# A change to a kernel

A Trainium2 kernel in Tile. Each change is traced through the code before it is run; then its result is given, and at the end why.

## The inputs

From the reference program:

~~~python
D_MODEL = 1024
BATCH = 1
SEQ = 256
DEPTH = 2
HEAD_DIM = 64
A_HEADS = 4
A_CONFIGS = ((128, 1), (512, 4), (2048, 16))
B_HEADS = 4
B_KV_HEADS = 2
B_WINDOW = 128
ROPE_THETA = 150000.0
C_HEADS = 8
C_KV_HEADS = 2
CMP_BLOCK = 32
CMP_STRIDE = 16
CMP_HIDDEN = 256
SEL_BLOCK = 64
SEL_TOPK = 16
C_WINDOW = 512
BLOCK = 128
REL_BUCKETS = 32
REL_MAX_DIST = 2048
D_FF = 4 * D_MODEL
MIX_WIDTH = (A_HEADS + B_HEADS + C_HEADS) * HEAD_DIM
DN_ALPHA = (2 * DEPTH) ** 0.25
DN_BETA = (8 * DEPTH) ** -0.25
LN_EPS = 1e-5
NEG = -1e30
FORCE = 1e4
IN_WIDTHS = (
    A_HEADS * HEAD_DIM, A_HEADS * HEAD_DIM, A_HEADS * HEAD_DIM,
    B_HEADS * HEAD_DIM, B_KV_HEADS * HEAD_DIM, B_KV_HEADS * HEAD_DIM,
    C_HEADS * HEAD_DIM,
    C_KV_HEADS * HEAD_DIM, C_KV_HEADS * HEAD_DIM,
    C_KV_HEADS * HEAD_DIM, C_KV_HEADS * HEAD_DIM,
    C_KV_HEADS * HEAD_DIM, C_KV_HEADS * HEAD_DIM,
    C_HEADS * 3,
)
N_IN = sum(IN_WIDTHS)
_drawn_inputs = setup_inputs
def setup_inputs(seed: int = 0) -> dict:
    key = jax.random.key(seed)
    ks = jax.random.split(key, 16)
    f32 = jnp.float32
    nrm = lambda k, shape, s: jax.random.normal(k, shape, f32) * s
    return {
        "x": nrm(ks[0], (BATCH, SEQ, D_MODEL), 1.0),
        "c": nrm(ks[1], (BATCH, D_MODEL), 1.0),
        "positions": jnp.broadcast_to(jnp.arange(SEQ, dtype=jnp.int32), (BATCH, SEQ)),
        "w_in": nrm(ks[2], (DEPTH, D_MODEL, N_IN), D_MODEL ** -0.5),
        "w_out": nrm(ks[3], (DEPTH, MIX_WIDTH, D_MODEL), DN_BETA * MIX_WIDTH ** -0.5),
        "rel_bias": nrm(ks[4], (REL_BUCKETS, A_HEADS + C_HEADS), 0.2),
        "sinks": nrm(ks[5], (DEPTH, B_HEADS), 1.0),
        "cmp_pos": nrm(ks[6], (DEPTH, 2, CMP_BLOCK, HEAD_DIM), 0.1),
        "cmp_w1": nrm(ks[7], (DEPTH, 2, CMP_BLOCK * HEAD_DIM, CMP_HIDDEN), (CMP_BLOCK * HEAD_DIM) ** -0.5),
        "cmp_w2": nrm(ks[8], (DEPTH, 2, CMP_HIDDEN, HEAD_DIM), CMP_HIDDEN ** -0.5),
        "mlp_w1": nrm(ks[9], (DEPTH, D_MODEL, D_FF), D_MODEL ** -0.5),
        "mlp_w2": nrm(ks[10], (DEPTH, D_FF, D_MODEL), DN_BETA * D_FF ** -0.5),
        "ada_w": nrm(ks[11], (DEPTH, D_MODEL, 6 * D_MODEL), 0.1 * D_MODEL ** -0.5),
        "ada_b": nrm(ks[12], (DEPTH, 6 * D_MODEL), 0.01),
        "ln_g": 1.0 + nrm(ks[13], (DEPTH, 2, D_MODEL), 0.02),
        "ln_b": nrm(ks[14], (DEPTH, 2, D_MODEL), 0.02),
    }
def setup_inputs(seed=0):
    import zlib
    import numpy as np
    out = dict(_drawn_inputs(seed))
    spreads = {}
    factors = {'rel_bias': 4.184, 'sinks': 8.0, 'cmp_pos': 5.082, 'ada_b': 4.644}
    for name, (base, spread) in spreads.items():
        noise = np.random.default_rng([zlib.crc32(name.encode()), seed]).standard_normal(out[name].shape)
        drawn = base * np.exp(spread * noise) if base else spread * noise
        out[name] = __import__('jax').numpy.asarray(drawn.astype(out[name].dtype))
    for name, factor in factors.items():
        out[name] = (out[name] * factor).astype(out[name].dtype)
    return out
~~~

## The kernel

This version passes the check below. Parts that the changes do not touch are left out, as marked.

~~~python
import math
from contextlib import ExitStack
import numpy as np
import concourse.bass as bass
import concourse.tile as tile
from concourse import mybir
from concourse._compat import with_exitstack
F32 = mybir.dt.float32
F32R = mybir.dt.float32r
I32 = mybir.dt.int32
AF = mybir.ActivationFunctionType
OP = mybir.AluOpType
AX = mybir.AxisListType
PSUM = bass.MemoryType.PSUM
DRAM = bass.MemoryType.DRAM
S, D, DEPTH, FF, N_IN = 256, 1024, 2, 4096, 2584
KC = D // 128
NCMP = 15
BIG = 1e30
LN_EPS = 1e-5
RT2 = math.sqrt(2.0)
GELU_C = math.sqrt(2.0 / math.pi)
NTOE = 384
AT = (4, 2, 6, 4, 5, 5)
GROUPS = ((0, 4, 0), (4, 8, 32))
_c = lambda o, n=64: list(range(o, o + n))
T_TILES = (
    [_c(1792, 128), _c(1920, 128), _c(2048, 128), _c(2304, 128)]
# ... lines 29 to 32 left out
VC_COLS = _c(2176, 128) + _c(2432, 128) + _c(2560, 24)
VAB_COLS = _c(512, 256) + _c(1152, 128)
NVC, NVAB = len(VC_COLS), len(VAB_COLS)
_FIRST = [c for t in T_TILES[:10] for c in t] + VC_COLS
NFIRST = len(_FIRST)
_LATE = [("t10", 0, 8, T_TILES[10]), ("vab0", 0, 4, VAB_COLS), ("vab1", 4, 4, VAB_COLS),
         ("t11", 0, 8, T_TILES[11] + T_TILES[12]), ("t13", 0, 8, T_TILES[13] + T_TILES[14])]
CHUNKS = [[(f"k{k}", k, 1, _FIRST) for k in range(KC)] + _LATE,
          [("vc0", 0, 6, VC_COLS), ("vc1", 6, 2, VC_COLS)]
          + [(f"t{t}", 0, 8, T_TILES[t] + T_TILES[t + 1]) for t in (0, 2, 4, 6, 8)] + _LATE]
CHUNK_OFF = [{}, {}]
# ... lines 44 to 48 left out
W_IN_SIZE = _o
MIX_ROWS = ([r for g in range(4) for r in _c(512 + 64 * g) + _c(512 + 64 * (g + 4))]
            + [r for t in range(2) for r in _c(256 + 64 * t) + _c(256 + 64 * (t + 2))]
            + _c(0, 256))
ADA = {1: (1024, 1536, 0, 512), 2: (4096, 4608, 3072, 3584)}
GATE = {3: 2048, 4: 5120}
def _consts():
# ... lines 56 to 73 left out
    vmask = (i[:, None] // 16 == np.arange(8)[None, :]).astype(np.float32)
    return np.concatenate([ident, swap64, swap32, maskb, cmask, cval, frq, sgn, mhalf, sel, vmask], axis=1)
def _onehot():
    d = (NTOE - 1 - 127) - np.arange(NTOE) + 0
# ... lines 78 to 88 left out
    out[32, 0] = np.where(ok, a, BIG)
    return out
CO = dict(ident=0, swap64=128, swap32=256, maskb=384, cmask=640, cval=672, frq=704, sgn=705, mhalf=706, sel=707, vmask=739)
NCO = 747
# ... lines 93 to 97 left out
def trunk_kernel(ctx: ExitStack, tc: tile.TileContext, a):
    nc = tc.nc
    pool = lambda name, bufs=1, **k: ctx.enter_context(tc.tile_pool(name=name, bufs=bufs, **k))
    cst = pool("cst")
    big = pool("big")
    raw = pool("raw", 4)
    spl = pool("spl", 10)
    att = pool("att")
    sm = pool("sm", 3)
    ps = pool("ps", 2, space=PSUM)
    dr = pool("dr", space=DRAM)
    p1 = cst.tile([128, NP1], F32, name="p1")
    nc.sync.dma_start(p1, a["p1"])
    def rawload(src, n=2048):
        t = raw.tile([128, 2048], F32, name="raw", tag="raw")
        nc.sync.dma_start(t[:, :n], src)
        return t
    def flat(src, off, n):
        return bass.AP(tensor=src.tensor, offset=src.offset + off, ap=[[n, 128], [1, n]])
    co = cst.tile([128, NCO], F32, name="co")
    ident = co[:, 0:128]
    sw64, sw32 = co[:, 128:256], co[:, 256:384]
    cc = lambda k, n: co[:, CO[k]:CO[k] + n]
    p2 = cst.tile([128, NP2], F32, name="p2")
    pp = lambda k, o, n: p2[:, P2[k] + o:P2[k] + o + n]
    se = cst.tile([128, 3, KC], F32, name="se")
    cT = p1[:, 0:KC]
# ... lines 125 to 129 left out
    crep = cst.tile([128, KC, 32], F32, name="crep")
    nc.vector.tensor_copy(crep, se[:, 2][:, :, None].to_broadcast([128, KC, 32]))
    hT = big.tile([128, 2, KC, S], F32R, name="hT")
    ones = cst.tile([128, 32], F32, name="ones")
    nc.vector.memset(ones, 1.0)
    ROUND = {}
    def gemv_mm(gv, t, kc, j, cols, width, start, stop):
        nc.tensor.matmul(gv[32 * j:32 * j + 32, :width], crep[:, kc, :], t[:, cols:cols + width],
                         start=start, stop=stop, tile_position=(0, 32 * j), skip_group_check=True)
    def parts(t, n, eng=None):
        hi = spl.tile([128, 1024], F32R, name="whi", tag="w")[:, :n]
        lo = spl.tile([128, 1024], F32R, name="wlo", tag="w")[:, :n]
        nc.scalar.activation(hi, t, AF.Copy)
        (eng or nc.vector).tensor_tensor(lo, t, hi.bitcast(F32), op=OP.subtract)
        return hi, lo
    def split(t, rows, n):
        out = []
        for piece in pieces(t, rows, n, out):
            piece()
        return out
    def pieces(t, rows, n, out, step=None):
        step = step or 1024 // n
        def piece(i, k):
            def run(eng=None):
                hi, lo = parts(t[:, i * n:(i + k) * n], k * n, eng)
                out.extend((hi[:, j * n:(j + 1) * n], lo[:, j * n:(j + 1) * n]) for j in range(k))
            return run
        return [piece(i, min(step, rows - i)) for i in range(0, rows, step)]
    def gemv(l, r, dve=False, early=0):
        gate = r in GATE
        w = 256 if gate else 512
        nk = 2 if gate else 1
        if dve:
            acc = [att.tile([128, D], F32, name="qk", tag="qk", bufs=3) for _ in range(1 if gate else 2)]
        else:
            gv = ps.tile([128, 512], F32, name="gv", tag="pt")
        ahead = []
        for st in range(KC // nk):
            load = lambda i: rawload(a["adag"][l, r - 3, i] if gate else a["ada"][l, r - 1, i])
            if st == 0 and early:
                ahead += [load(i) for i in range(early)]
                yield
            t = ahead[st] if st < len(ahead) else load(st)
            for k in range(nk):
                kc = st * nk + k
                if dve:
                    for i, ac in enumerate(acc):
                        src = t[:, (k + i) * D:(k + i + 1) * D]
                        if kc == 0:
# ... lines 179 to 185 left out
        if dve:
            gv = ps.tile([128, 512], F32, name="gv", tag="pt")
            for j in range(4):
                nc.tensor.matmul(gv[32 * j:32 * j + 32, :w], ones,
                                 acc[j * w // D][:, j * w % D:j * w % D + w], start=True, stop=True,
                                 tile_position=(0, 32 * j), skip_group_check=True)
        rs = u2("rs")
        nc.scalar.activation(rs[:, :w], gv[:, :w], AF.Copy)
        if gate:
# ... lines 195 to 199 left out
            gd = dr.tile([4, 256], F32, name=f"gd{l}{r}")
            nc.sync.dma_start(gd, rs[0:128:32, :256])
            G = big.tile([128, D], F32, name="G")
            nc.sync.dma_start(G, bass.AP(tensor=gd.tensor, offset=gd.offset, ap=[[0, 128], [1, D]]))
            ROUND[l, r] = G
            return
        tp = ps.tile([128, 4, 128], F32, name="tp", tag="pt")
        for i in range(4):
            nc.tensor.transpose(tp[:, i, :], rs[:, i * 128:(i + 1) * 128], ident)
        md = sm.tile([128, 4, 4], F32, name="md")
        ab = {(0, 2): 0, (1, 1): 1, (1, 2): 2}[l, r]
        nc.vector.tensor_tensor(md, tp[:, :, 0:128:32],
                                pp("ab", 16 * ab, 16).rearrange("p (i j) -> p i j", i=4), op=OP.add)
        sb = sm.tile([128, 2, 4, 2], F32, name="sb", bufs=3)
# ... lines 214 to 220 left out
    def filler(k):
        for _ in range(k):
            while fill:
                try:
                    next(fill[0])
                    break
                except StopIteration:
                    fill.pop(0)
    def first_h(kc):
        gv = ps.tile([128, 512], F32, name="gv", tag="pt")
# ... lines 231 to 238 left out
        md = sm.tile([128, 2], F32, name="md0")
# ... lines 240 to 246 left out
        nc.scalar.activation(hT[:, 0, kc], h32, AF.Copy)
        nc.vector.tensor_tensor(hT[:, 1, kc], h32, hT[:, 0, kc].bitcast(F32), op=OP.subtract)
    def first_chunk(kc, prs, vs):
        off, _, n = CHUNK_OFF[0][f"k{kc}"]
# ... lines 251 to 264 left out
    def wchunk(l, name):
        off, nk, n = CHUNK_OFF[l][name]
        t = rawload(flat(a["w_in"][l], off, nk * n), nk * n)
        return split(t, nk, n)
    def t_pair(w, n=2):
        o = ps.tile([128, n, S], F32, name="mm", tag="mm")
        for i in range(n):
            c = slice(i * 128, (i + 1) * 128)
            for kc in range(KC):
                hi, lo = w[kc]
                nc.tensor.matmul(o[:, i], hi[:, c], hT[:, 0, kc], start=kc == 0, stop=False, skip_group_check=True)
                nc.tensor.matmul(o[:, i], hi[:, c], hT[:, 1, kc], start=False, stop=False, skip_group_check=True)
                nc.tensor.matmul(o[:, i], lo[:, c], hT[:, 0, kc], start=False, stop=kc == KC - 1,
                                 skip_group_check=True)
        return o
    def v_mm(o, b, kc, hi, lo):
        t = slice(b * 128, (b + 1) * 128)
        nc.tensor.matmul(o, hT[:, 0, kc, t], hi, start=kc == 0, stop=False)
        nc.tensor.matmul(o, hT[:, 0, kc, t], lo, start=False, stop=False)
        nc.tensor.matmul(o, hT[:, 1, kc, t], hi, start=False, stop=kc == KC - 1)
    def v_tile(ws, b, n):
        o = ps.tile([128, n], F32, name="mmv", tag="mm")
        t = slice(b * 128, (b + 1) * 128)
        for x_, w_ in ((0, 0), (1, 0), (0, 1)):
            for kc in range(KC):
                nc.tensor.matmul(o, hT[:, x_, kc, t], ws[kc][w_], start=kc == 0 and x_ + w_ == 0,
                                 stop=kc == KC - 1 and w_ == 1)
        return o
    class Norm:
        def __init__(self, b, halves, G, lnb):
            self.b, self.halves, self.G, self.lnb = b, halves, G, lnb
            self.r = new_P().rearrange("p g k -> p (g k)")
            self.st = sm.tile([128, 2, 6], F32, name="st")
        def half(self, h):
            self.times(h)
            self.sums(h)
            self.spread(h)
        def times(self, h):
            self.tmp = u2("tmp")
            nc.vector.tensor_tensor(self.tmp, self.halves[h], self.G[:, h * 512:(h + 1) * 512], op=OP.mult)
        def sums(self, h):
            s = slice(h * 512, (h + 1) * 512)
            nc.vector.scalar_tensor_tensor(self.r[:, s], x[:, self.b, s], RT2, self.tmp, op0=OP.mult, op1=OP.add)
        def spread(self, h):
            nc.vector.bn_stats(self.st[:, h], self.r[:, h * 512:(h + 1) * 512])
        def stats(self):
            mv = self.mv = sm.tile([128, 2], F32, name="mv")
            nc.vector.bn_aggr(mv, self.st)
            ve = self.ve = sm.tile([128, 3], F32, name="ve")
            nc.vector.tensor_scalar(ve[:, 0:1], mv[:, 1:2], LN_EPS, None, op0=OP.add)
            nc.gpsimd.tensor_tensor(ve[:, 1:2], ve[:, 0:1], cc("mhalf", 1), op=OP.pow)
        def scaled(self):
            r, mv, ve = self.r, self.mv, self.ve
            nc.vector.scalar_tensor_tensor(ve[:, 2:3], mv[:, 0:1], -1.0, ve[:, 1:2], op0=OP.mult, op1=OP.mult)
            nc.scalar.activation(r[:, 512:], r[:, 512:], AF.Identity, bias=ve[:, 2:3], scale=ve[:, 1:2])
            nc.vector.tensor_scalar(r[:, :512], r[:, :512], mv[:, 0:1], ve[:, 1:2], op0=OP.subtract, op1=OP.mult)
        def keep(self, eng):
            for h in range(2):
                s = slice(h * 512, (h + 1) * 512)
                eng.tensor_tensor(x[:, self.b, s], self.r[:, s], self.lnb[:, 0, s], op=OP.mult)
                eng.tensor_tensor(x[:, self.b, s], x[:, self.b, s], self.lnb[:, 1, s], op=OP.add)
        def store(self):
            for h in range(2):
                s = slice(h * 512, (h + 1) * 512)
                nc.sync.dma_start(a["out"][0, self.b * 128:(self.b + 1) * 128, s], x[:, self.b, s])
    def load_ln(l, s):
        t = big.tile([128, 2, D], F32, name="lnb", bufs=1)
        for i, k in enumerate(("ln_g", "ln_b")):
            src = a[k]
            nc.sync.dma_start(t[:, i], bass.AP(tensor=src.tensor, offset=src.offset + (2 * l + s) * D,
                                               ap=[[0, 128], [1, D]]))
        return t
    class MakeH:
        def __init__(self, b, r, sb):
            self.t, self.r, self.sb = slice(b * 128, (b + 1) * 128), r, sb
            self.h32, self.tp = [None, None], [None, None]
        def turn(self, jj):
            tp = self.tp[jj] = ps.tile([128, 4, 128], F32, name="tp", tag="pt")
            for i in range(4):
                nc.tensor.transpose(tp[:, i, :], self.r[:, (jj * 4 + i) * 128:(jj * 4 + i + 1) * 128], ident)
        def modulate(self, jj):
            tp, sb = self.tp[jj], self.sb
            h3 = self.h32[jj] = u2("h32").rearrange("p (k t) -> p k t", k=4)
            for i in range(4):
                s_, b_ = sb[:, 0, i, jj:jj + 1], sb[:, 1, i, jj:jj + 1]
                if jj:
                    nc.scalar.activation(h3[:, i], tp[:, i], AF.Identity, bias=b_, scale=s_)
                else:
                    nc.vector.tensor_scalar(h3[:, i], tp[:, i], s_, b_, op0=OP.mult, op1=OP.add)
        def high(self, jj):
            nc.scalar.activation(hT[:, 0, jj * 4:jj * 4 + 4, self.t], self.h32[jj], AF.Copy)
        def low(self, jj):
            ks = slice(jj * 4, jj * 4 + 4)
            return nc.vector.tensor_tensor(hT[:, 1, ks, self.t], self.h32[jj], hT[:, 0, ks, self.t].bitcast(F32),
                                    op=OP.subtract)
    def transition(products, accs, G, lnb, rnd, before, work):
        N = [Norm(b, accs[b], G, lnb) for b in range(2)]
        H = [MakeH(b, N[b].r, ROUND[rnd]) for b in range(2)]
        E = mybir.EngineType
        with tc.manual_schedule(engines={E.DVE, E.Activation, E.Pool}):
            before[0]()
            for h in range(2):
                products(0, (h,))
                N[0].half(h)
            N[0].stats()
            before[1](nc.gpsimd)
            before[2](nc.gpsimd)
            N[0].scaled()
            for jj in range(2):
                H[0].turn(jj)
            products(1, (0, 1))
            H[0].modulate(0)
            H[0].modulate(1)
            N[1].times(0)
            H[0].high(0)
            H[0].high(1)
            for p in before[3:]:
                p(nc.gpsimd)
            H[0].low(0)
            N[1].sums(0)
            H[0].low(1)
            N[1].spread(0)
            N[1].half(1)
            N[1].stats()
            work[0](0)
            N[1].scaled()
            work[1](0)
            for jj in range(2):
                H[1].turn(jj)
            H[1].modulate(0)
            H[1].modulate(1)
            H[1].high(0)
            H[1].high(1)
            H[1].low(0)
            end = H[1].low(1)
            for b in range(2):
                N[b].keep(nc.gpsimd)
            for w in work:
                w(1)
        return end.ins
    bias = cst.tile([128, 12, 256], F32, name="bias")
    cosT = cst.tile([128, S], F32, name="cosT")
    sinT = cst.tile([128, S], F32, name="sinT")
    flip = cst.tile([128, 128], F32, name="flip")
    def bias_rows():
        oh = new_P().rearrange("p g k -> p (g k)")[:33, :2 * NTOE].rearrange("p (g n) -> p g n", g=2)
        nc.sync.dma_start(oh, a["oh"])
        nc.sync.dma_start(flip, a["flip"])
        rb = cst.tile([33, 64], F32, name="rb")
        nc.vector.memset(rb, 1.0)
        for h0, n, c in GROUPS:
            nc.sync.dma_start(rb[0:32, c:c + n], a["rel_bias"][:, h0:h0 + n])
        o = ps.tile([128, 512], F32, name="bt", tag="pt")
        for g, (h0, n, c) in enumerate(GROUPS):
            nc.tensor.matmul(o[c:c + 32, :NTOE], rb[:, c:c + 32], oh[:, g, :], start=True, stop=True,
                             tile_position=(0, c), skip_group_check=True)
        v = u2("bv")[:64, :NTOE]
        nc.vector.tensor_copy(v, o[:64, :NTOE])
        out = []
        for g, (h0, n, c) in enumerate(GROUPS):
            d = dr.tile([8, NTOE], F32, name=f"bd{g}")
            nc.gpsimd.dma_start(d[:n], v[c:c + n])
            out.append(d)
        return out
    def bias_tables(bd):
        for g, h0, n in ((1, 4, 4), (1, 8, 4), (0, 0, 4)):
            d = bd[g]
            t = new_P().rearrange("p h k -> p (h k)")
            nc.gpsimd.dma_start(t.rearrange("p (h k) -> p h k", h=n),
                              bass.AP(tensor=d.tensor, offset=d.offset + (4 * NTOE if h0 == 8 else 0),
                                      ap=[[1, 128], [NTOE, n], [1, 256]]))
            for i in range(0, n, 2):
                o = ps.tile([128, 512], F32, name="bt", tag="pt")
                nc.tensor.matmul(o, flip, t[:, i * 256:(i + 2) * 256], start=True, stop=True)
                nc.vector.tensor_copy(bias[:, h0 + i:h0 + i + 2, :].rearrange("p h k -> p (h k)"), o)
                yield
    def rope_tables():
        pi32 = att.tile([128, S], I32, name="pi32", tag="pTc", bufs=2)
        src = a["positions"]
        nc.sync.dma_start(pi32, bass.AP(tensor=src.tensor, offset=src.offset, ap=[[0, 128], [1, S]]))
        t = new_P()
        an, k, f = t[:, 0], t[:, 1], t[:, 2]
        nc.vector.tensor_copy(an, pi32)
        nc.vector.tensor_scalar(an, an, cc("frq", 1), None, op0=OP.mult)
        magic = 1.5 * 2 ** 23
        nc.vector.tensor_scalar(k, an, 1.0 / (2 * math.pi), magic, op0=OP.mult, op1=OP.add)
        nc.vector.tensor_scalar(k, k, magic, None, op0=OP.subtract)
        c1 = 6.28125
        c2 = float(np.round((2 * math.pi - c1) * 2 ** 20) / 2 ** 20)
        c3 = 2 * math.pi - c1 - c2
        for c in (c1, c2, c3):
            nc.vector.scalar_tensor_tensor(an, k, -c, an, op0=OP.mult, op1=OP.add)
        nc.vector.scalar_tensor_tensor(f, an, -1.0, an, op0=OP.mult, op1=OP.max)
        nc.vector.tensor_scalar(f, f, -1.0, math.pi / 2, op0=OP.mult, op1=OP.add)
        nc.scalar.activation(cosT, f, AF.Sin)
        nc.vector.tensor_scalar(k, an, -1.0, math.pi, op0=OP.mult, op1=OP.add)
        nc.vector.tensor_tensor(f, an, k, op=OP.min)
        nc.vector.tensor_scalar(k, an, -1.0, -math.pi, op0=OP.mult, op1=OP.add)
        nc.vector.tensor_tensor(f, f, k, op=OP.max)
        nc.scalar.activation(sinT, f, AF.Sin)
        nc.vector.tensor_scalar(sinT, sinT, cc("sgn", 1), None, op0=OP.mult)
    def softmax_head(s, P, mask, init, negm, den):
        nc.vector.tensor_tensor_reduce(out=P, in0=s, in1=mask, scale=1.0, scalar=init,
                                       op0=OP.add, op1=OP.min, accum_out=negm)
        nc.scalar.activation(P, P, AF.Exp, bias=negm, scale=-1.0, accum_out=den)
    def scale_P(act, P, by):
        if act:
            nc.scalar.activation(P, P, AF.Copy, scale=by)
        else:
            nc.vector.tensor_scalar(P, P, by, None, op0=OP.mult)
    def transposed(P, kb):
        tp = ps.tile([128, 4, 128], F32, name="tp", tag="pt")
        for g in range(4):
            nc.tensor.transpose(tp[:, g, :], P[:, g, kb * 128:(kb + 1) * 128], ident)
        pT = u2("pT")
        nc.scalar.activation(pT, tp.rearrange("p g q -> p (g q)"), AF.Copy)
        return pT
    def u2(name):
        return att.tile([128, 512], F32, name=name, tag="u2", bufs=11)
    def new_P():
        return att.tile([128, 4, S], F32, name="P", bufs=4)
    def mixed(MX, chunk, n, src, cnt):
        for i in range(0, cnt, 2):
            m = MX[(chunk + i) // 2]
            hi = m[:, 0, :, n * 128:(n + 1) * 128]
            lo = m[:, 1, :, n * 128:(n + 1) * 128]
            s3 = src[:, i:i + 2]
            nc.scalar.activation(hi, s3, AF.Copy)
            nc.vector.tensor_tensor(lo, s3, hi.bitcast(F32), op=OP.subtract)
    def c_unit(C, n, gp, kv):
        nk = 128 * (n + 1)
        qs = slice(n * 128, (n + 1) * 128)
        hs = slice(64 * kv, 64 * kv + 64)
        if n not in C.acc:
            C.acc[n] = ps.tile([128, 4, 128], F32, name="acc", tag="acc")
        acc = C.acc[n].rearrange("p g q -> p (g q)")
        P = new_P()
        sx = sm.tile([128, 3, 2, 2], F32, name="sxt")
        for i in range(2):
            g = 2 * gp + i
            s = ps.tile([128, 2, nk], F32, name="s", tag="sc")
# ... lines 506 to 515 left out
        for kb in range(n + 1):
            pT = transposed(P, kb)
            for br in range(2):
                nc.tensor.matmul(acc[hs, 256 * gp:256 * gp + 256],
                                 C.vc[:, kb, 128 * br + 64 * kv:128 * br + 64 * kv + 64],
                                 pT[:, 256 * br:256 * br + 256],
                                 start=gp == 0 and br == 0 and kb == 0, stop=False, skip_group_check=True)
    def c_cmp(C, n):
        qs = slice(n * 128, (n + 1) * 128)
        sc = ps.tile([128, 4, 2, 16], F32, name="sc", tag="sc")
        for g in range(4):
            nc.tensor.matmul(sc[:, g], C.q[g][:, qs], KCT, start=True, stop=True)
        t = att.tile([128, 8, 16], F32, name="cs")
        bc = lambda v: v[:, None, :].to_broadcast([128, 8, NCMP])
        rc = lambda v: v[:, :, None].to_broadcast([128, 8, NCMP])
        mrow = cc("cmask", 32)[:, n * 16:n * 16 + NCMP]
        vrow = cc("cval", 32)[:, n * 16:n * 16 + NCMP]
        ct = t[:, :, :NCMP]
        sx = sm.tile([128, 3, 8], F32, name="sx")
        nc.vector.tensor_tensor(ct, sc.rearrange("p g k c -> p (g k) c")[:, :, :NCMP], bc(mrow), op=OP.add)
        nc.vector.tensor_reduce(sx[:, 0], ct, axis=AX.X, op=OP.min)
        nc.vector.tensor_tensor(ct, ct, rc(sx[:, 0]), op=OP.subtract)
        nc.scalar.activation(ct, ct, AF.Exp, scale=-1.0)
        nc.vector.tensor_tensor(ct, ct, bc(vrow), op=OP.mult)
# ... lines 540 to 546 left out
        tp = ps.tile([128, 4, 128], F32, name="tp", tag="pt")
        nc.tensor.transpose(tp[:, 0, :], PC.rearrange("p h c -> p (h c)"), ident)
        pTc = att.tile([128, 256], F32, name="pTc", tag="pTc", bufs=2)
        pTc = pTc[:, :128]
        nc.scalar.activation(pTc, tp[:, 0, :], AF.Copy)
        for g in range(4):
            nc.tensor.matmul(C.acc[n][:, g, :], C.vcr[:, g].rearrange("p k d -> p (k d)"), pTc,
                             start=False, stop=g == 3, skip_group_check=True)
        mixed(C.MX, 0, n, C.acc[n], 4)
    def attn_ab(n, which, q_of, k_of, vcols, vtok, MX, l):
        nk = 128 * (n + 1)
        qs = slice(n * 128, (n + 1) * 128)
        P = new_P()
        sx = sm.tile([128, 4, 4], F32, name="sxt2")
        for pr in range(2):
            s = ps.tile([128, 2, nk], F32, name="s", tag="sc")
# ... lines 563 to 579 left out
        acc = ps.tile([128, 2, 128], F32, name="acc2", tag="acc")
        if which == "b":
            for kb in range(n + 1):
                for kv in range(2):
                    nc.tensor.matmul(acc.rearrange("p g q -> p (g q)")[64 * kv:64 * kv + 64],
                                     vtok[:, kb, vcols + 64 * kv:vcols + 64 * kv + 64],
                                     pTs[kb][:, 256 * kv:256 * kv + 256], start=kb == 0, stop=kb == n,
                                     skip_group_check=True)
            mixed(MX, 4, n, acc, 2)
        else:
            for pr in range(2):
                for e in range(2):
                    h = 2 * pr + e
                    for kb in range(n + 1):
                        nc.tensor.matmul(acc[64 * e:64 * e + 64, pr, :],
                                         vtok[:, kb, vcols + 64 * h:vcols + 64 * h + 64],
                                         pTs[kb][:, 128 * h:128 * h + 128], start=kb == 0, stop=kb == n,
                                         skip_group_check=True)
            mixed(MX, 6, n, acc, 2)
    PC = cst.tile([128, 8, 16], F32, name="PC")
    nc.vector.memset(PC, 0.0)
    KCT = cst.tile([128, 2, 16], F32, name="KCT")
    nc.vector.memset(KCT, 0.0)
    nsink = [cst.tile([128, 4], F32, name=f"nsink{l}") for l in range(DEPTH)]
    def compress(l, ct, C):
        Fs = [u2("F").rearrange("p (c a b) -> p c a b", c=16, a=2) for _ in range(2)]
        v = att.tile([128, 4, 32], F32, name="u", bufs=1)
        for i, F in enumerate(Fs):
            nc.gpsimd.memset(F.rearrange("p c a b -> p (c a) b")[:, :, NCMP:], 0.0)
            sw = ps.tile([128, S], F32, name="sw", tag="pt")
            nc.tensor.matmul(sw, sw64, ct[:, i], start=True, stop=True)
            pos = pp("pos", (2 * l + i) * 16, 16)
            for kv in range(2):
                for par in range(2):
                    hs = slice(64 * par, 64 * par + 64)
                    src = (ct[:, i] if kv == par else sw)[hs]
                    view = bass.AP(tensor=src.tensor, offset=src.offset + par,
                                ap=[src.ap[0], [2, 16], [16, NCMP]])
                    eng = nc.gpsimd if kv == par else nc.vector
                    eng.tensor_tensor(F[hs, :, kv, :NCMP], view, pos[hs, :, None].to_broadcast([64, 16, NCMP]),
                                            op=OP.add)
        yield
        for i, F in enumerate(Fs):
            o = ps.tile([128, S], F32, name="cp", tag="mm")
# ... lines 624 to 630 left out
            pt = att.tile([128, S], F32, name="cpt", bufs=1)
            nc.scalar.activation(pt, o, AF.Copy)
            hid = ps.tile([128, 2, 32], F32, name="hid", tag="sc")
            for half in range(2):
                nc.tensor.matmul(hid[:, half], pt[:, half * 128:(half + 1) * 128], cc("sel", 32),
                                 start=True, stop=True)
            nc.vector.tensor_copy(v[:, 2 * i:2 * i + 2], hid)
            yield
        w = att.tile([128, 4, 32], F32, name="uw", bufs=1)
# ... lines 640 to 643 left out
        gK = att.tile([128, 2, 32], F32, name="gK", bufs=1)
        nc.vector.scalar_tensor_tensor(gK, w[:, 0:2], 1.0, v[:, 0:2], op0=OP.add, op1=OP.mult)
        gV = att.tile([128, 2, 4, 32], F32, name="gV", bufs=1)
        for half in range(2):
            rep = lambda z: z[:, 2 + half, None, :].to_broadcast([128, 4, 32])
            nc.vector.scalar_tensor_tensor(gV[:, half], rep(w), 1.0, rep(v), op0=OP.add, op1=OP.mult)
        w2 = pp("w2", l * 256, 256).rearrange("p (i h n) -> p i h n", i=2, h=2)
        o = ps.tile([128, 64], F32, name="cv", tag="sc")
# ... lines 652 to 659 left out
        o = ps.tile([128, 64], F32, name="cv2", tag="sc")
# ... lines 661 to 669 left out
    def rope(o, n, scale):
        t = u2("ct").rearrange("p (n t) -> p n t", n=2)[:, :n]
        nc.scalar.activation(t, o, AF.Copy, scale=scale)
        r = u2("rp").rearrange("p (n t) -> p n t", n=2)[:, :n]
        for i in range(n):
            sw = ps.tile([128, S], F32, name="sw", tag="pt")
            nc.tensor.matmul(sw, sw32, t[:, i], start=True, stop=True)
            nc.vector.tensor_tensor(r[:, i], sw, sinT, op=OP.mult)
            nc.vector.tensor_tensor(t[:, i], t[:, i], cosT, op=OP.mult)
            nc.vector.tensor_tensor(r[:, i], r[:, i], t[:, i], op=OP.add)
        return r
    def qk():
        return att.tile([128, 4, S], F32, name="qk", tag="qk", bufs=3)
    QS = -0.125
    xT = big.tile([128, KC, S], F32, name="x", tag="x")
    prs = [ps.tile([128, 2, S], F32, name="mm", tag=t)
           for t in ("pt", "sc", "sc", "mm", "mm")]
    vs = [ps.tile([128, NVC], F32, name="mmv", tag="acc") for _ in range(2)]
    btab = iter(())
# ... lines 689 to 695 left out
        if kc == AT[1]:
            bd = bias_rows()
        if kc == AT[2]:
            nc.sync.dma_start(p2, a["p2"])
        if kc == AT[3]:
            btab = bias_tables(bd)
        if kc == AT[4]:
            rope_tables()
        if kc >= AT[5]:
            next(btab, None)
    for _ in btab:
        pass
    for l in range(DEPTH):
        nc.vector.tensor_scalar(nsink[l], pp("sink", 4 * l, 4), -1.0, None, op0=OP.mult)
    fill += [gemv(0, 3), gemv(0, 2)]
    x = None
    for l in range(DEPTH):
        C = type("C", (), {})()
        C.acc = {}
        vc = C.vc = u2("vc").rearrange("p (n t) -> p n t", n=2)
        gt = C.gt = att.tile([128, 2, 24], F32, name="gt")
        def vc_out(b, o):
            nc.scalar.activation(vc[:, b], o[:, :256], AF.Copy)
            nc.scalar.activation(gt[:, b], o[:, 256:], AF.Exp, scale=-1.0)
        def gates():
            nc.vector.tensor_scalar(gt, gt, 1.0, None, op0=OP.add)
            nc.vector.reciprocal(gt, gt)
        KK = C.KK = u2("KK").rearrange("p (n t) -> p n t", n=2)
        qC = qk()
        C.q = [qC[:, g] for g in range(4)]
        ct = u2("ct").rearrange("p (n t) -> p n t", n=2)
        vab = att.tile([128, 2, NVAB], F32, name="vab")
        B = {}
        def vab_out():
            ws = wchunk(l, "vab0") + wchunk(l, "vab1")
            for b in range(2):
                nc.scalar.activation(vab[:, b], v_tile(ws, b, NVAB), AF.Copy)
        def bk_out():
            B["k"] = rope(t_pair(wchunk(l, "t10"), 1), 1, 1.0)[:, 0]
        def q_out(i, o):
            nc.scalar.activation(qC[:, 2 * i:2 * i + 2], o, AF.Copy, scale=QS)
        def a_out(i):
            if i == 0:
                B["a"] = qk()
            nc.scalar.activation(B["a"][:, 2 * i:2 * i + 2], t_pair(wchunk(l, ("t11", "t13")[i])), AF.Copy,
                                 scale=(QS, 1.0)[i])
        def b_unit(n):
            attn_ab(n, "b", lambda h: B["q"][64 * (h // 2):64 * (h // 2) + 64, h % 2],
                    lambda h: B["k"][64 * (h // 2):64 * (h // 2) + 64], 256, vab, MX, l)
        def a_unit(n):
            attn_ab(n, "a", lambda h: B["a"][64 * (h % 2):64 * (h % 2) + 64, h // 2],
                    lambda h: B["a"][64 * (h % 2):64 * (h % 2) + 64, 2 + h // 2], 0, vab, MX, l)
        MX = C.MX = [att.tile([128, 2, 2, S], F32R, name="mx", bufs=4) for _ in range(4)]
        unit = lambda n, gp, kv: c_unit(C, n, gp, kv)
        if l == 0:
            nc.scalar.activation(KK, prs[1], AF.Copy)
            q_out(0, prs[2])
            for b in range(2):
                vc_out(b, vs[b])
            gates()
            q_out(1, prs[3])
            nc.scalar.activation(ct, prs[0], AF.Copy)
            B["q"] = rope(prs[4], 2, QS)
            cmp = compress(l, ct, C)
            next(cmp)
            step = lambda: next(cmp)
            todo = [bk_out, vab_out, step, step, lambda: a_out(0), step, lambda: a_out(1), lambda: None]
        else:
            ws, wk = [], []
            before = []
            for name, out in (("vc0", ws), ("vc1", ws), ("t2", wk)):
                off, nk, n = CHUNK_OFF[l][name]
                before += pieces(rawload(flat(a["w_in"][l], off, nk * n), nk * n), nk, n, out)
            def first(b):
                o = v_tile(wk, b, 256)
                t = u2("kr")[:, :256]
                nc.scalar.activation(t, o, AF.Copy)
                tp = ps.tile([128, 4, 128], F32, name="tp", tag="pt")
                for i in range(2):
                    nc.tensor.transpose(tp[:, i], t[:, i * 128:(i + 1) * 128], ident)
                nc.scalar.activation(KK[:, :, b * 128:(b + 1) * 128], tp[:, :2], AF.Copy)
            finish((l, 1), before, (lambda b: vc_out(b, v_tile(ws, b, NVC)), first))
            fill.append(gemv(1, 3, True))
            gates()
            q_out(0, t_pair(wchunk(l, "t4")))
            q_out(1, t_pair(wchunk(l, "t6")))
            def ct_out():
                nc.scalar.activation(ct, t_pair(wchunk(l, "t0")), AF.Copy)
            def bq_out():
                B["q"] = rope(t_pair(wchunk(l, "t8")), 2, QS)
            cmp = compress(l, ct, C)
            step = lambda: next(cmp)
            def both(*fs):
                return lambda: [f() for f in fs]
            todo = [both(ct_out, step), bq_out, step, both(bk_out, step), vab_out, step,
                    lambda: a_out(0), lambda: a_out(1)]
        for i, (n, gp, kv) in enumerate((n, gp, kv) for n in range(2) for gp in range(2) for kv in range(2)):
            unit(n, gp, kv)
            todo[i]()
            filler(1)
        c_cmp(C, 0)
        c_cmp(C, 1)
        for n in range(2):
            b_unit(n)
            filler(1)
        for n in range(2):
            a_unit(n)
            filler(1)
        if l == 0:
            x = big.tile([128, 2, D], F32, name="x", tag="x")
            nc.sync.dma_start(x, a["x"])
        filler(100)
        lnb = load_ln(l, 0)
        accs = [[ps.tile([128, 512], F32, name="wo", tag=t) for _ in range(2)] for t in ("mm", "sc")]
        WO = []
        def wo(b, c2, hs):
            for k, h in ((k, h) for k in range(2) for h in hs):
                c = 2 * c2 + k
                hi, lo = WO[c]
                mh, ml = MX[c2][:, 0, k, b * 128:(b + 1) * 128], MX[c2][:, 1, k, b * 128:(b + 1) * 128]
                s = slice(h * 512, h * 512 + 512)
                o = accs[b][h]
                nc.tensor.matmul(o, mh, hi[:, s], start=c == 0, stop=False)
                nc.tensor.matmul(o, mh, lo[:, s], start=False, stop=False)
                nc.tensor.matmul(o, ml, hi[:, s], start=False, stop=c == 7)
        for c2 in range(2):
            WO.extend(split(rawload(a["w_out"][l, c2]), 2, 1024))
            for b in range(2):
                wo(b, c2, (0, 1))
        for c2 in range(2, 4):
            WO.extend(split(rawload(a["w_out"][l, c2]), 2, 1024))
        NG = FF // 256
        W1, W2, FT = {}, {}, {}
        def w1_steps(g):
            W1[g] = []
            return pieces(rawload(a["mlp_w1"][l, g]), 8, 256, W1[g])
        def load_w1(g):
            for p in w1_steps(g):
                p()
        def new_f():
            return att.tile([128, 2, 2, S], F32R, name="mx", bufs=4)
        def m1_rows(g, b):
            if b == 0:
                FT[g] = new_f()
            o = v_tile(W1[g], b, 256)
            t = u2("fr")
            nc.scalar.activation(t[:, :256], o, AF.Relu)
            nc.scalar.activation(t[:, 256:], t[:, :256], AF.Square)
            tp = ps.tile([128, 4, 128], F32, name="tp", tag="pt")
            for i in range(2):
                nc.tensor.transpose(tp[:, i], t[:, 256 + i * 128:384 + i * 128], ident)
            ts = slice(b * 128, (b + 1) * 128)
            nc.scalar.activation(FT[g][:, 0, :, ts], tp[:, :2], AF.Copy)
            nc.vector.tensor_tensor(FT[g][:, 1, :, ts], tp[:, :2], FT[g][:, 0, :, ts].bitcast(F32), op=OP.subtract)
        def m1(g):
            load_w1(g)
            f = FT[g] = new_f()
            o = t_pair(W1[g])
            rs = new_P().rearrange("p (a k) t -> p a k t", a=2)
            nc.scalar.activation(rs[:, 0], o, AF.Relu)
            nc.scalar.activation(rs[:, 1], rs[:, 0], AF.Square)
            nc.scalar.activation(f[:, 0], rs[:, 1], AF.Copy)
            nc.vector.tensor_tensor(f[:, 1], rs[:, 1], f[:, 0].bitcast(F32), op=OP.subtract)
        def load_w2(g):
            W2[g] = split(rawload(a["mlp_w2"][l, g]), 2, 1024)
        def m2(g, b, hs):
            f = FT[g]
            t = slice(b * 128, (b + 1) * 128)
            for i, h in ((i, h) for i in range(2) for h in hs):
                o = accs[b][h]
                s = slice(h * 512, h * 512 + 512)
                hi, lo = W2[g][i]
                first, lastk = g == 0 and i == 0, g == NG - 1 and i == 1
                nc.tensor.matmul(o, f[:, 0, i, t], hi[:, s], start=first, stop=False)
                nc.tensor.matmul(o, f[:, 0, i, t], lo[:, s], start=False, stop=False)
                nc.tensor.matmul(o, f[:, 1, i, t], hi[:, s], start=False, stop=lastk)
        EARLY = 2
        before = [p for g in range(EARLY) for p in w1_steps(g)]
        end = transition(lambda b, h: [wo(b, c2, h) for c2 in (2, 3)], accs, ROUND[l, 3], lnb, (l, 2), before,
                         [lambda b, g=g: m1_rows(g, b) for g in range(EARLY)])
        fill.append(gemv(l, 4, True))
        if l == 0:
            fill += [gemv(1, 1, True), gemv(1, 2, True)]
        lnb = load_ln(l, 1)
        accs = [[ps.tile([128, 512], F32, name="m2", tag=t) for _ in range(2)] for t in ("acc", "sc")]
        for g in range(NG - 2):
            if g + 2 < NG:
                m1(g + 2)
            load_w2(g)
            for b in range(2):
                m2(g, b, (0, 1))
            with tc.issue_after(end):
                filler(1 + g % 2)
        filler(100)
        for g in (NG - 2, NG - 1):
            load_w2(g)
        tail = lambda b, h, m2=m2: [m2(g, b, h) for g in (NG - 2, NG - 1)]
        if l < DEPTH - 1:
            finish = lambda *z, tail=tail, accs=accs, G=ROUND[l, 4], lnb=lnb: transition(tail, accs, G, lnb, *z)
        else:
            for b in range(2):
                n = Norm(b, accs[b], ROUND[l, 4], lnb)
                for h in range(2):
                    tail(b, (h,))
                    n.half(h)
                n.stats()
                n.scaled()
                n.keep(nc.vector)
                n.store()
def _layout(i):
    np32 = lambda v: np.ascontiguousarray(v)
    x, c = np.asarray(i["x"])[0], np.asarray(i["c"])[0]
    w_in, w_out = np.asarray(i["w_in"]), np.asarray(i["w_out"])
    ada_w, ada_b = np.asarray(i["ada_w"]), np.asarray(i["ada_b"])
    ln_g, ln_b = np.asarray(i["ln_g"]), np.asarray(i["ln_b"])
    o = {}
    o["xT"] = x.T.reshape(KC, 128, S).transpose(1, 0, 2).copy()
    o["x"] = x.reshape(2, 128, D).transpose(1, 0, 2)
    o["positions"] = np.asarray(i["positions"]).reshape(1, S)
    o["co"], o["oh"], o["flip"] = _consts(), _onehot(), np.eye(128, dtype=np.float32)[::-1]
    o["rel_bias"] = np.asarray(i["rel_bias"])
    parts = []
    for l in range(DEPTH):
        for _, k0, nk, cols in CHUNKS[l]:
            w = w_in[l][k0 * 128:(k0 + nk) * 128][:, cols]
            parts.append(w.reshape(nk, 128, len(cols)).transpose(1, 0, 2).ravel())
    o["w_in"] = np.concatenate(parts).reshape(DEPTH, W_IN_SIZE)
    o["w_out"] = w_out[:, MIX_ROWS].reshape(DEPTH, 4, 2, 128, D).transpose(0, 1, 3, 2, 4).reshape(DEPTH, 4, 128, 2 * D)
    w1 = np.asarray(i["mlp_w1"])
    o["mlp_w1"] = w1.reshape(DEPTH, KC, 128, 16, 256).transpose(0, 3, 2, 1, 4).reshape(DEPTH, 16, 128, 2048)
    w2 = np.asarray(i["mlp_w2"])
# ... lines 927 to 943 left out
    for l, r in ((0, 2), (1, 1), (1, 2)):
        v = np.stack([ada_b[l][s:s + 512].reshape(4, 128) for s in ADA[r]], 1)
        p2.append(v.reshape(16, 128).T)
    for l, s in ((0, 0), (0, 1), (1, 0)):
        for v in (ln_g, ln_b):
            p2.append(v[l, s].reshape(2, 4, 128).transpose(1, 0, 2).reshape(8, 128).T)
    p2.append(np.asarray(i["cmp_pos"]).reshape(DEPTH * 2 * 16, 128).T)
    p2.append(np.asarray(i["cmp_w2"]).reshape(DEPTH, 2, 2, 128, 64).transpose(3, 0, 1, 2, 4).reshape(128, 512))
    p2.append(np.broadcast_to(np.asarray(i["sinks"]).reshape(1, 8), (128, 8)))
    o["p2"] = np.concatenate(p2, 1)
    o["ln_g"], o["ln_b"] = ln_g, ln_b
    return {k: np32(v) for k, v in o.items()}
def kernel(**inputs):
    import concourse.bacc as _bacc
# ... lines 958 to 960 left out
    for name, v in _layout(inputs).items():
        arrays[f"in_{name}_dram"] = v
        args[name] = nc.dram_tensor(f"in_{name}_dram", v.shape, mybir.dt.from_np(v.dtype), kind="ExternalInput").ap()
    args["out"] = nc.dram_tensor("out_0_dram", (1, S, D), F32, kind="ExternalOutput").ap()
    with tile.TileContext(nc) as tc:
        trunk_kernel(tc, args)
    r = _run(nc, [arrays], core_ids=[0])
    return r.results[0]["out_0_dram"]
~~~

## The check

Each version is built for the chip and then run in the instruction-level simulator with its race detector on. The run must end, and the outputs must be finite and agree with the reference within bounds. A version can fail by a data race, a semaphore race, a deadlock, NaN or inf, wrong values, a read of memory that it has not written, or a refusal by the build. The simulator fills memory that was never written with NaN and refuses most reads of bytes that still belong to an earlier tile. Tile gives a tile its slot at its first write; tiles of one tag take their slots in the order in which the code first writes them, while other ready work may be reordered; a deadlock over slots is found when the kernel is built.

## Change 1, to the kernel above

~~~diff
--- before.py
+++ after.py
@@ -378,29 +378,35 @@
             N[1].times(0)
             H[0].high(0)
             H[0].high(1)
-            for p in before[3:]:
-                p(nc.gpsimd)
+            before[3](nc.gpsimd)
             H[0].low(0)
             N[1].sums(0)
             H[0].low(1)
             N[1].spread(0)
             N[1].half(1)
             N[1].stats()
-            work[0](0)
+            late = [work[0](0)]
+            for p in before[4:]:
+                p(nc.gpsimd)
+            late.append(work[1](0))
             N[1].scaled()
-            work[1](0)
             for jj in range(2):
                 H[1].turn(jj)
             H[1].modulate(0)
             H[1].modulate(1)
+            for f in late:
+                if f:
+                    f()
             H[1].high(0)
             H[1].high(1)
             H[1].low(0)
             end = H[1].low(1)
             for b in range(2):
                 N[b].keep(nc.gpsimd)
-            for w in work:
-                w(1)
+            late = [w(1) for w in work]
+            for f in late:
+                if f:
+                    f()
         return end.ins
     bias = cst.tile([128, 12, 256], F32, name="bias")
     cosT = cst.tile([128, S], F32, name="cosT")
@@ -846,7 +852,8 @@
                 nc.tensor.transpose(tp[:, i], t[:, 256 + i * 128:384 + i * 128], ident)
             ts = slice(b * 128, (b + 1) * 128)
             nc.scalar.activation(FT[g][:, 0, :, ts], tp[:, :2], AF.Copy)
-            nc.vector.tensor_tensor(FT[g][:, 1, :, ts], tp[:, :2], FT[g][:, 0, :, ts].bitcast(F32), op=OP.subtract)
+            return lambda: nc.vector.tensor_tensor(FT[g][:, 1, :, ts], tp[:, :2], FT[g][:, 0, :, ts].bitcast(F32),
+                                                   op=OP.subtract)
         def m1(g):
             load_w1(g)
             f = FT[g] = new_f()
~~~

### Trace

1. The diff, hunk by hunk.
 - Hunk 1a, `transition`: the loop over `before[3:]` becomes the single `before[3](nc.gpsimd)`. It touches `spl` tag `w`.
 - Hunk 1b: `work[0](0)` now puts its return value in `late`, then `before[4:]` run, then `work[1](0)`, and only then `N[1].scaled()`. It touches `spl` tag `w`, `ps` tags `mm` and `pt`, and `att` tags `u2` and `mx`.
 - Hunk 1c: the closures in `late` run after `H[1].modulate(0)` and `H[1].modulate(1)`.
 - Hunk 1d: the closing `w(1)` calls also collect closures and run them afterwards.
 - Hunk 2, `m1_rows`: the DVE subtraction that writes `FT[g][:, 1, :, ts]` from `tp[:, :2]` becomes a returned lambda.

2. Piece counts in the transition after attention. `EARLY = 2`, and `w1_steps(g)` calls `pieces(..., 8, 256, W1[g])` with step 1024 // 256 = 4, so there are two pieces per g and four in all. Pieces 0 and 1 fill `W1[0]`, and 2 and 3 fill `W1[1]`. `before[4:]` is empty. `work[0](0)` reads 8 entries of `W1[0]` and `work[1](0)` reads 8 of `W1[1]`, both complete by then. No index error arises here.

3. Piece counts in the transition called through `finish`. `VC_COLS` has 128 + 128 + 24 = 280 columns, so the step is 1024 // 280 = 3. `vc0` with 6 rows gives 2 pieces, `vc1` with 2 rows gives 1, and `t2` with 8 rows of 256 gives 2. That is 5 pieces. `ws` is full after `before[2]`. `wk` gets rows 0 to 3 from `before[3]` and rows 4 to 7 from `before[4]`, which still runs before `work[1](0)`, that is `first(0)`. The moved piece therefore precedes its reader.

4. Return values. `vc_out` has no return, so the `lambda b: vc_out(...)` returns None, and `first` returns None too. `if f:` skips both. `m1_rows` returns a lambda that holds its own `g`, `tp` and `ts`, so the two closures refer to two different tiles. Each closure is called once, and `FT[g][:, 1, :, ts]` is written for both b before any `m2` reads it. The values would be unchanged.

5. Moving `work[1](0)` ahead of `N[1].scaled()`. It reads `hT` tokens 0 to 127, which `H[0].high` and `H[0].low` wrote earlier in the order. `N[1].scaled()` touches `r`, `mv` and `ve` of block 1 only. No data dependence is reversed. `v_tile` takes tag `mm`, where `accs[0]` held both slots in this transition; their last readers are `N[0].times(0)` and `times(1)`, earlier on DVE. The second `mmv` reuses a slot freed in the same way. This closes.

6. The `pt` tag. `ps = pool("ps", 2, space=PSUM)` gives each tag two slots, and the tags `pt`, `sc`, `mm` and `acc` take 2 each, 8 banks in all, which is the number of PSUM banks the Trainium skill's page "PSUM — Partial Sum Buffer" gives per partition. A `tp` tile of `[128, 4, 128]` F32 is 2048 bytes, one bank. Question: how long does each `tp` of `m1_rows` now live? Its readers are the ACT copy into `FT[g][:, 0, :, ts]` and the deferred subtraction. The slot cannot be released before the latter.

7. The `pt` slots by hand for the first transition, l = 0.
 - `H[0].turn(0)` takes slot A and `H[0].turn(1)` takes slot B (or the reverse).
 - `H[0].modulate(0)` on DVE frees A; `H[0].modulate(1)` on ACT frees B.
 - `work[0](0)` writes its `tp` through `nc.tensor.transpose`: slot A. The copy on ACT reads it. The subtraction is held in `late[0]`.
 - `work[1](0)` writes its `tp`: slot B. The subtraction is held in `late[1]`.
 - `H[1].turn(0)` first writes a third `tp` of tag `pt`. Both slots still have an outstanding reader.
 Before the change, each subtraction followed its copy inside `m1_rows`, ahead of both `H[1].turn` calls, so A and B were free at this point.

8. Question: can the deferred subtractions run before `H[1].turn(0)` and release A or B? Their inputs are ready, so a free scheduler could pull them forward. They sit, however, inside `with tc.manual_schedule(engines={E.DVE, E.Activation, E.Pool})`, whose engine set includes DVE; this reads as keeping the written order on DVE. The written DVE order there is `H[1].modulate(0)`, which is `nc.vector.tensor_scalar(h3[:, i], tp[:, i], ...)` for jj = 0, then `late[0]`, then `late[1]`. `H[1].modulate(0)` reads the tile that `H[1].turn(0)` writes.

9. The cycle closes as follows. `H[1].turn(0)` on PE needs a `pt` slot. Slots A and B wait for `late[0]` and `late[1]` on DVE. Those stand behind `H[1].modulate(0)` on DVE. `H[1].modulate(0)` waits for `H[1].turn(0)`. PE is outside the manual set, but reordering PE cannot help: tiles of one tag are first written in code order, so `H[1].turn(0)` cannot take its slot ahead of the two `m1_rows` tiles, and no other `pt` tile intervenes. Timing plays no part.

10. The remaining places. At the end of `transition`, `w(1)` for g = 0 and 1 again holds two `pt` tiles, but the closures follow at once with no third `pt` tile between, after both `H[1]` tiles are read; that alone would close. In the `finish` transition, `work` holds no closures, and the `tp` in `first` is read only by an ACT copy, so `pt` turns over normally. The deferred write hits half 1 of `FT`, disjoint from the half 0 that ACT writes, and reads half 0 after that write. The operands are legal: DVE takes one PSUM input and one SBUF input.

11. Unseen lines: `gemv` and `compress` are partly left out and also use `pt`, but neither is called inside this transition, so they do not bear on the cycle. `manual_schedule` is not described beyond its arguments; its reading as written order is the one assumption. Weighed together, the slot cycle is met first, in layer 0, on every schedule that honours the DVE order. Nothing found points to wrong values or a race. The forecast is a deadlock over the two `pt` slots, found when the kernel is built.

Verdict before the run: it deadlocks (chance of passing: 4 in 100).

### Result

The version deadlocked.

~~~text
DeadlockException: Deadlock detected!
Tile whi_2152 (needed by I-2154, InstActivation from kernel.py::142) is waiting for a slot of tag 'w' of pool 'spl' (bufs=10); all of that tag's slots are held by whi_1852, whi_1893, whi_1897, whi_1952, whi_2148, wlo_1853, wlo_1894, wlo_1898, wlo_1953, wlo_2149.
Tile raw_2315 (needed by I-2316, InstDMACopy from kernel.py::113) is waiting for a slot of tag 'raw' (without tag= or offset=, a tile's tag is its name) of pool 'raw' (bufs=4); all of that tag's slots are held by raw_2146, raw_2211, raw_2246, raw_2250.
Tile tp_2038 (needed by I-2039, InstMatmult from kernel.py::344) is waiting for a slot of tag 'pt' of pool 'ps' (bufs=2); all of that tag's slots are held by tp_1998, tp_2031.
Tile lnb_5090 (needed by I-5091, InstDMACopy from kernel.py::334) is waiting for a slot of tag 'lnb' (without tag= or offset=, a tile's tag is its name) of pool 'big' (bufs=1); all of that tag's slots are held by lnb_2139.
If the tiles on a line above must be live at the same time, raise bufs= for their tag or give some of them another tag.
  line 972, in kernel: with tile.TileContext(nc) as tc:
~~~

## Trying a fix

Step 9 found it: `tp_2038`, from `H[1].turn(0)` at line 344, wants a `pt` slot while `tp_1998` and `tp_2031` await closures written behind `H[1].modulate(0)`. The `w`, `raw` and `lnb` lines follow from that stall. The repair empties `late` between `N[1].scaled()` and the turns.

~~~diff
--- before.py
+++ after.py
@@ -391,11 +391,11 @@
             late.append(work[1](0))
             N[1].scaled()
+            for f in late:
+                if f:
+                    f()
             for jj in range(2):
                 H[1].turn(jj)
             H[1].modulate(0)
             H[1].modulate(1)
-            for f in late:
-                if f:
-                    f()
             H[1].high(0)
             H[1].high(1)
~~~

Both subtractions now precede `H[1].modulate(0)` on DVE and need only their transposes and ACT copies, so both `pt` slots can return without the turns. They still come after `N[1].scaled()`. In the `finish` transition the five pieces take ten `w` tiles, exactly the ten slots, once the tail's eight are released, as before the change. The closing pair has no third `pt` tile in its way. The main remaining risk is a hidden wait elsewhere. Chance of passing: 91 in 100.

The patched version passed the check.

The pass confirms that emptying `late` ahead of `H[1].turn` lets the kernel build, with outputs within bounds; the patched version was not run on a chip. The patch cures the fault. It gives up the part of hunk 1c that put the subtractions behind both `modulate` calls, so `H[1].modulate(0)` again stands behind them on DVE. The subtraction of `work[0](0)` still stands behind `N[1].scaled()`; that of `work[1](0)` stood there already before the change. Neither is deferred past a moved piece: `before[4:]` is empty where the closures exist, and the `finish` transition has no closures. The closing pair needs no mending.

## Why change 1 failed

The rule comes from the message and the code: a slot stays held until its tile's last reader has run, and two slots cannot hold three live tiles. Before the change each subtraction ran inside `m1_rows`, ahead of both `H[1].turn` calls, so in the written order the tiles of both `m1_rows` calls had met their last readers before the turns wanted a slot.

On a chip. The build stops while the instructions are being ordered, so no program exists and nothing reaches a chip.

The trace in hindsight. Steps 7 to 9 decided it, and they hold. Recounted, 4 pieces after attention, 5 through `finish` and 8 banks all stand. Step 8 rested on an assumption, that `manual_schedule` keeps the written order on DVE; both runs are consistent with it, since a free DVE order could have released a slot, and moving the closures forward in the written order was enough for the patched version to pass. The first run also settles step 11's doubt: the waiting tile is a `tp` from `turn`, not one of the left-out lines. The trace did not foresee the lines on `w`, `raw` and `lnb`, which the pass shows to be no separate fault. It named no second fault, and none showed.

To carry over. When a change defers the last reader of a tile on an engine whose order is fixed by hand, count the live tiles of that tag at each later first write, and check whether the deferred reader stands behind an instruction that needs that later tile.
